# A change to a kernel

A Trainium2 kernel in raw Bass. Each change is traced through the code before it is run; then its result is given, and at the end why.

## The inputs

From the reference program:

~~~python
D_MODEL = 1024
BATCH = 1
SEQ = 512
DEPTH = 2
CHUNK = 64
N_META = 16
D_FF = 2816
N_BRANCH = 3
BRANCH_W = 512
RW_HEADS = 8
RW_HEAD = 64
RW_LORA_W = 64
RW_LORA_A = 64
RW_LORA_G = 128
RW_COLS = 3 * BRANCH_W + RW_LORA_W + RW_LORA_A + RW_LORA_G
RW_GN_EPS = 64e-5
ML_HEADS = 4
ML_HEAD = 128
ML_CONV = 4
ML_CHUNK = 64
ML_COLS = 4 * BRANCH_W + 2 * ML_HEADS
DSA_HEADS = 8
DSA_HEAD = 64
DSA_LATENT = 128
IDX_HEADS = 8
IDX_HEAD = 64
TOPK_MAX = 256
QBLOCK = 128
DSA_COLS = BRANCH_W + DSA_LATENT + IDX_HEADS * IDX_HEAD + IDX_HEAD + IDX_HEADS
GATE_COLS = N_BRANCH * D_MODEL
N_IN = RW_COLS + ML_COLS + DSA_COLS + GATE_COLS
NORM_EPS = 1e-6
kernel_name = "hybrid_rwkv7_mlstm_dsa_macaron_encoder"
_drawn_inputs = setup_inputs
def setup_inputs(seed: int = 0) -> dict:
    key = jax.random.key(seed)
    ks = iter(jax.random.split(key, 32))
    f32 = jnp.float32
    def nrm(shape, scale):
        return jax.random.normal(next(ks), shape, f32) * scale
    return {
        "x": nrm((BATCH, SEQ, D_MODEL), 1.0),
        "meta_tokens": nrm((N_META, D_MODEL), 1.0),
        "norm_gain": 1.0 + nrm((DEPTH, 6, D_MODEL), 0.02),
        "ffn_w_in": nrm((DEPTH, 2, D_MODEL, 2 * D_FF), D_MODEL ** -0.5),
        "ffn_w_out": nrm((DEPTH, 2, D_FF, D_MODEL), D_FF ** -0.5),
        "w_in": nrm((DEPTH, D_MODEL, N_IN), D_MODEL ** -0.5),
        "rw_mu": jax.random.uniform(next(ks), (DEPTH, RW_COLS), f32),
        "rw_w0": jnp.linspace(-6.5, -1.5, BRANCH_W, dtype=f32) + nrm((DEPTH, BRANCH_W), 0.1),
        "rw_w_up": nrm((DEPTH, RW_LORA_W, BRANCH_W), RW_LORA_W ** -0.5),
        "rw_a0": nrm((DEPTH, BRANCH_W), 0.1),
        "rw_a_up": nrm((DEPTH, RW_LORA_A, BRANCH_W), RW_LORA_A ** -0.5),
        "rw_g_up": nrm((DEPTH, RW_LORA_G, BRANCH_W), RW_LORA_G ** -0.5),
        "rw_k_k": 0.85 + nrm((DEPTH, BRANCH_W), 0.02),
        "rw_k_a": 1.0 + nrm((DEPTH, BRANCH_W), 0.02),
        "rw_r_k": nrm((DEPTH, RW_HEADS, RW_HEAD), 0.1),
        "rw_gn_gain": 1.0 + nrm((DEPTH, BRANCH_W), 0.02),
        "rw_gn_bias": nrm((DEPTH, BRANCH_W), 0.02),
        "ml_conv_w": nrm((DEPTH, ML_CONV, 2 * BRANCH_W), ML_CONV ** -0.5),
        "ml_conv_b": nrm((DEPTH, 2 * BRANCH_W), 0.02),
        "ml_i_bias": nrm((DEPTH, ML_HEADS), 0.1),
        "ml_f_bias": jnp.linspace(3.0, 6.0, ML_HEADS, dtype=f32) + nrm((DEPTH, ML_HEADS), 0.1),
        "ml_norm_gain": 1.0 + nrm((DEPTH, BRANCH_W), 0.02),
        "dsa_kv_norm": 1.0 + nrm((DEPTH, DSA_LATENT), 0.02),
        "dsa_w_uk": nrm((DEPTH, DSA_HEADS, DSA_HEAD, DSA_LATENT), DSA_HEAD ** -0.5),
        "dsa_w_uv": nrm((DEPTH, DSA_HEADS, DSA_LATENT, DSA_HEAD), DSA_LATENT ** -0.5),
        "w_branch": nrm((DEPTH, N_BRANCH, BRANCH_W, D_MODEL), BRANCH_W ** -0.5),
        "w_out": nrm((DEPTH, D_MODEL, D_MODEL), D_MODEL ** -0.5),
    }
def setup_inputs(seed=0):
    import zlib
    import numpy as np
    out = dict(_drawn_inputs(seed))
    spreads = {}
    factors = {'rw_k_k': 3.073,
     'rw_gn_gain': 2.938,
     'ml_conv_b': 2.812,
     'ml_i_bias': 64.0,
     'ml_norm_gain': 2.836,
     'dsa_kv_norm': 3.766}
    for name, (base, spread) in spreads.items():
        noise = np.random.default_rng([zlib.crc32(name.encode()), seed]).standard_normal(out[name].shape)
        drawn = base * np.exp(spread * noise) if base else spread * noise
        out[name] = __import__('jax').numpy.asarray(drawn.astype(out[name].dtype))
    for name, factor in factors.items():
        out[name] = (out[name] * factor).astype(out[name].dtype)
    return out
~~~

## The kernel

This version passes the check below. Parts that the changes do not touch are left out, as marked.

~~~python
import math
from contextlib import ExitStack
import numpy as np
import concourse.bass as bass
from concourse import mybir
F32 = mybir.dt.float32
F32R = mybir.dt.float32r
ALU = mybir.AluOpType
ACT = mybir.ActivationFunctionType
AX = mybir.AxisListType.X
ds = bass.ds
P = 128
D_MODEL, SEQ, N_META, DEPTH, D_FF = 1024, 512, 16, 2, 2816
T = SEQ + N_META
H2 = T // 2
KD = D_MODEL // P
# ... lines 17 to 21 left out
C_KIDX = C_DSA + BW + P + 512
C_GATE = C_KIDX + 64 + 8
# ... lines 24 to 33 left out
G_NORM, G_CONVW, G_CONVB, G_MU, G_W0, G_A0, G_KK, G_KA, G_RK, G_GG, G_GB, G_MLN, G_KVN = (
    0, 48, 80, 88, 102, 106, 110, 114, 118, 122, 126, 130, 134)
G_END = 135
# ... lines 37 to 41 left out
ST_ = [(s, min(P, T - s)) for s in range(0, T, P)]
# ... lines 43 to 56 left out
def build_program(nc, x, meta_tokens, norm_gain, ffn_w_in, ffn_w_out, w_in, rw_mu, rw_w0, rw_w_up,
# ... lines 58 to 61 left out
    with ctx:
# ... lines 63 to 67 left out
        def S(name):
            if name not in named:
                if len(named) == len(signals):
                    signals.append(sem(f"signal{len(signals)}"))
                named[name] = signals[len(named)]
            return named[name]
        def sb(stack, name, shape, dt=F32, side="left"):
            names[name] = names.get(name, 0) + 1
            return stack.enter_context(nc.sbuf_tensor(f"{name}_{names[name]}", shape, dt, side=side))
        PS = ctx.enter_context(nc.psum_tensor("PS", [P, 8, 512], F32))
# ... lines 78 to 83 left out
        ones = sb(ctx, "ones", [P, P])
# ... lines 85 to 89 left out
        prm = sb(ctx, "prm", [P, G_END])
# ... lines 91 to 232 left out
                self.rq = sb(st, "rq", [P, 2, 8])
# ... lines 234 to 268 left out
            def column_sums(self, src, first, last):
                for j, (t0, n) in enumerate(ST_):
                    ins = nc.tensor.matmul(self.sums[0:n, 64 * j:64 * j + 64], src[:, t0:t0 + n], ones[:, 0:64],
                                           start=first and j == 0, stop=last, skip_group_check=True)
                return ins
# ... lines 274 to 331 left out
                    v.sem_inc(S("sums_read"), 1)
# ... lines 333 to 361 left out
        class Out:
# ... lines 363 to 378 left out
            def add(self, v):
# ... lines 380 to 385 left out
        def phase_ffn(hh, hl, l, which, pre, gain):
            with ExitStack() as st:
# ... lines 388 to 397 left out
                first = [(t, k0) for k0 in (0, 4) for t in range(2)] + [(t, k0) for t in (2, 3) for k0 in (0, 4)]
# ... lines 399 to 401 left out
                with nc.Block() as block:
# ... lines 403 to 488 left out
                    def _(act):
# ... lines 490 to 494 left out
                        def silu(i, j):
                            act.wait_ge(S("gate_out"), 2 * i + j + 1)
                            nc.scalar.activation(sg[:, j], sg[:, j], ACT.Silu).then_inc(act_evac, 1)
# ... lines 498 to 552 left out
        def phase_merge(gates, y_of, mh, ml, l, gain, st):
# ... lines 554 to 562 left out
            units = [("b", 0, m, 0) for m in range(KD)]
# ... lines 564 to 574 left out
            with nc.Block() as block:
                @block.sync
                def _(sp):
                    for u, (kind, s, m, k0) in enumerate(units):
                        if u >= R:
                            sp.wait_ge(S("split"), u - R + 1)
                        src = (wb[:, 4 * s:4 * s + 4, m * P:(m + 1) * P] if kind == "b" else
# ... lines 582 to 623 left out
                def _(pe):
                    for u, (kind, s, m, k0) in enumerate(units):
                        pe.wait_ge(S("split"), u + 1)
                        n, q = (s - 1) * KD + m, s * KD + m
                        if kind == "g":
                            if k0 == 0 and n >= 2:
                                pe.wait_ge(act_evac, n - 1)
                            dst, x, high_, low_, nk = gate_ps(n), k0, uh, ul, KD
                        elif kind == "b":
                            if q >= 2:
                                pe.wait_ge(S("multiplied"), q - 1)
                            dst, x, high_, low_, nk = branch_ps(q), 0, yh, yl, 4
                        else:
# ... lines 637 to 643 left out
                            dst, x, high_, low_, nk = PS[:, 2 * (m % 4):2 * (m % 4) + 2, 0:H2], k0, mh, ml, KD
# ... lines 645 to 658 left out
                def _(v):
                    own = Chain(v, dve_own)
                    tt = nc.vector.tensor_tensor
# ... lines 662 to 713 left out
        def phase_rwkv(pj, pj_dsa, tok, y_of, l, st):
            s1, s2, s3, s4 = (sb(st, f"rw_s{i}", [P, 4, T]) for i in range(4))
            gup = sb(st, "gup", [P, BW])
            rq = sb(st, "rw_rq", [P, 8 * len(ST_)])
# ... lines 718 to 722 left out
            def widen(wide, name):
                for m in range(4):
                    nc.vector.tensor_copy(
                        wide[:, m].rearrange("p j (b n) -> p j b n", b=2),
                        rq[:].rearrange("p (j c) -> p j c", c=8)[:, :, 2 * m:2 * m + 2].unsqueeze(3)
                        .broadcast_to([P, len(ST_), 2, 64])).then_inc(S(name), 1)
# ... lines 729 to 747 left out
            def put(act, i, ps):
# ... lines 749 to 762 left out
            with nc.Block() as block:
                @block.sync
                def _(sp):
                    for u in range(dense.RING):
                        dense.load(sp, u)
                    for dst, src in ((lora[0:64], rw_w_up), (lora[64:P], rw_a_up), (gup[:], rw_g_up)):
                        sp.dma_start(dst, src[ds(l, 1)].rearrange("a k n -> (a k) n")).then_inc(loaded, 16)
# ... lines 770 to 782 left out
                def _(v):
# ... lines 784 to 789 left out
                    def mix(i):
                        t = ORDER[i]
                        v.wait_ge(S("d_out"), i + 1)
# ... lines 793 to 795 left out
                        v.sem_inc(S("mixed"), 1)
# ... lines 797 to 811 left out
                    nc.vector.reciprocal(rq[:], rq[:]).then_inc(S("kappa_recip"), 1)
# ... lines 813 to 815 left out
                    for m in range(4):
# ... lines 817 to 819 left out
                        v.sem_inc(S("kappa_scaled"), 1)
# ... lines 821 to 830 left out
                    v.sem_inc(S("kh_used"), 1)
# ... lines 832 to 841 left out
                def _(act):
                    def sigmoid(i):
                        act.wait_ge(S("lora"), i + 1)
                        m = i % 4
                        dst, c = (s1[:, m], G_W0) if i < 4 else (a_[:, m], G_A0)
                        nc.scalar.activation(halves(dst), slot(i), ACT.Sigmoid, bias=col(c, m)
                                             ).then_inc(S("sigmoid"), 1)
                    def decay(dst, src, scale):
                        nc.scalar.activation(dst, src, ACT.Exp, scale=scale).then_inc(S("decays"), 1)
# ... lines 851 to 858 left out
                    nc.scalar.activation(th[0:64], pj[0:64, T_WA], ACT.Tanh).then_inc(S("th"), 1)
# ... lines 860 to 890 left out
                    nc.scalar.activation(rq[:], rq[:], ACT.Sqrt).then_inc(S("kappa_rsqrt"), 1)
# ... lines 892 to 899 left out
                def _(pe):
# ... lines 901 to 908 left out
                    def spread_out(m):
# ... lines 910 to 942 left out
                    pe.wait_ge(S("d_out"), dense.tiles)
# ... lines 944 to 971 left out
            flat = lambda t: t.rearrange("p a n -> p (a n)")
# ... lines 973 to 975 left out
            with nc.Block() as block:
                @block.vector
                def _(v):
                    own = Chain(v, dve_own)
                    tt = nc.vector.tensor_tensor
                    def add_inputs(p, c):
# ... lines 982 to 984 left out
                        tt(state[:], sps, nn[:, c], ALU.add).then_inc(S("state"), 1)
                    nc.vector.memset(state[:], 0.0).then_inc(S("state"), 1)
                    for g in range(NG):
# ... lines 988 to 1000 left out
                        v.sem_inc(S("powers"), 1)
# ... lines 1002 to 1004 left out
                        v.sem_inc(S("powers"), 1)
# ... lines 1006 to 1014 left out
                        v.sem_inc(S("powers"), 1)
                        v.wait_ge(S("last_factor"), g + 1)
                        tt(zb[:], zps, za[:], ALU.add).then_inc(S("inverse"), 1)
# ... lines 1018 to 1027 left out
                        v.sem_inc(S("transfer_out"), 1)
# ... lines 1029 to 1065 left out
                def _(pe):
                    def both(dst, lhs, rhs, start=True, stop=True):
                        for sl in PAR:
                            last = nc.tensor.matmul(dst(sl), lhs(sl), rhs(sl), start=start, stop=stop,
                                                    skip_group_check=True)
                        return last
# ... lines 1072 to 1159 left out
            with nc.Block() as block:
# ... lines 1161 to 1164 left out
                def _(v):
# ... lines 1166 to 1184 left out
                    def gated(m):
                        v.wait_ge(S("joined"), m + 1)
                        v.wait_ge(S("gates"), m + 1)
                        stt(out=halves(y[:, m]), in0=halves(y[:, m]), scalar=col(G_GB, m), in1=pair(G_PAIR[m]),
                            op0=ALU.add, op1=ALU.mult).then_inc(S("gated"), 1)
                    bonus_terms(0)
                    for m in range(4):
                        v.wait_ge(S("sum_y"), m + 1)
                        stt(out=halves(y[:, m]), in0=pair(m), scalar=-1.0 / 64, in1=halves(y[:, m]),
                            op0=ALU.mult, op1=ALU.add).then_inc(S("centred"), 1)
# ... lines 1195 to 1199 left out
                    nc.vector.reciprocal(rq[:], rq[:]).then_inc(S("var_recip"), 1)
# ... lines 1201 to 1212 left out
                def _(act):
# ... lines 1214 to 1217 left out
                    nc.scalar.activation(rq[:], rq[:], ACT.Sqrt).then_inc(S("var_rsqrt"), 1)
                @block.tensor
                def _(pe):
                    def sums(src, weights, q, name):
                        for a in range(2):
                            last = nc.tensor.matmul(pair(q)[:, a], weights, src[:, a * H2:(a + 1) * H2],
                                                    start=True, stop=True)
                        last.then_inc(S(name), 1)
# ... lines 1226 to 1235 left out
                    def spread_out(m):
# ... lines 1237 to 1267 left out
        class Dense:
            UK, RING = 4, 3
# ... lines 1270 to 1289 left out
            def load(self, sp, u):
                r, (t, k0) = u % self.RING, self.order[u]
                if u >= self.RING:
                    sp.wait_ge(S("d_split"), u - self.RING + 1)
# ... lines 1294 to 1296 left out
            def high(self, act, u):
                r = u % self.RING
                act.wait_ge(landed[r], self.arrivals[u])
                if u >= self.RING:
                    act.wait_ge(S("d_unit"), u - self.RING + 1)
                nc.scalar.activation(self.WH[:, r], self.W[:, r], ACT.Copy).then_inc(S("d_high"), 1)
# ... lines 1303 to 1331 left out
            def blocks(self, pe, n):
                for i in range(self.given, self.given + n):
                    u = i // self.UK
                    t, k0 = self.order[u]
                    if i % self.UK == 0:
                        pe.wait_ge(S("d_split"), u + 1)
                        if k0 == 0 and self.freed[t]:
                            pe.wait_ge(S("d_out"), self.freed[t])
                    self.product(u, i % self.UK)
                self.given += n
            def after(self, act, given, whole=True):
                while whole and KD * (self.emptied + 1) <= given:
                    t = self.emptied
                    act.wait_ge(S("d_unit"), self.per * (t + 1))
                    bank = self.bank[t]
                    self.put(act, t, PS[:, bank:bank + 2, 0:H2]).then_inc(S("d_out"), 1)
                    self.emptied += 1
                while self.split < min(self.units, given // self.UK + self.RING):
                    self.high(act, self.split)
                    self.split += 1
        def phase_dsa(pj, tok, pj_ml, y_of, l, st):
# ... lines 1353 to 1367 left out
            flat = lambda b: PS[:, b:b + 2].rearrange("p a n -> p (a n)")
            ckv = pj[:, CKV]
            NQ = len(QT)
            put = lambda act, t, ps: nc.scalar.activation(halves(pj_ml[:, t]), ps, ACT.Copy)
            dense = Dense(st, w_in[ds(l, 1)].rearrange("a (k p) n -> p (a k) n", p=P),
                          [((0, RW_COLS + P * t, P),) for t in range(16)], put, (6,))
            START = (8, 4, 4)
            TWO, THREE = ((2, 2), (2, 2)), ((1, 2), (1, 2), (1, 1))
            PER_STEP = (TWO + THREE + TWO + TWO + THREE + TWO + TWO) * 2 + ((0, 0),) * H
# ... lines 1377 to 1386 left out
            with nc.Block() as block:
# ... lines 1388 to 1397 left out
                def _(pe):
# ... lines 1399 to 1420 left out
                    def turn(j, hd):
# ... lines 1422 to 1426 left out
                        if hd == 0 and j == NQ - 1:
                            pe.wait_ge(S("d_out"), dense.tiles)
                        for m in range(j + 1):
                            k0, kn = QT[m]
                            dst = meta(j)[:, 0:n] if m == 0 else PS[0:kn, 4, (m - 1) * P:(m - 1) * P + n]
                            last = nc.tensor.transpose(dst, lg[0:n, e % 3, k0:k0 + kn], ident[0:n, 0:n])
                        last.then_inc(S("probs_turned"), 1)
                    def values(j, a):
# ... lines 1435 to 1439 left out
                        for m in range(j + 1):
                            k0, kn = QT[m]
                            for b in range(2):
                                hd = 2 * a + b
                                last = nc.tensor.matmul(PS[64 * b:64 * b + 64, 5, 0:n], vh[0:kn, m, 64 * hd:64 * hd + 64],
                                                        pt[0:kn, b, m, 0:n], start=m == 0, stop=m == j,
                                                        skip_group_check=True)
# ... lines 1447 to 1493 left out
                def _(act):
# ... lines 1495 to 1528 left out
                    def values_out(j, a):
                        t0, n = QT[j]
                        act.wait_ge(S("value_made"), j * H // 2 + a + 1)
                        nc.scalar.activation(y_of[2][:, a, t0:t0 + n], PS[:, 5, 0:n], ACT.Copy).then_inc(S("y"), 1)
# ... lines 1533 to 1572 left out
                def _(v):
                    own = Chain(v, dve_own)
                    assert TOPK == 16 * H
                    def scores(j):
                        n, nk = QT[j][1], sum(QT[j])
                        for hd in range(H):
                            s, q = (j - 1) * H + hd, hd % 2
                            v.wait_ge(S("relu"), s + 1)
                            if hd == 0:
                                own(nc.vector.tensor_scalar(score[0:n, 0:nk], relu[0:n, q, 0:nk], wi[0:n, j, hd:hd + 1],
                                                            None, ALU.mult))
                            else:
                                own(nc.vector.scalar_tensor_tensor(
                                    out=score[0:n, 0:nk], in0=relu[0:n, q, 0:nk], scalar=wi[0:n, j, hd:hd + 1],
                                    in1=score[0:n, 0:nk], op0=ALU.mult, op1=ALU.add))
                            v.sem_inc(S("scored"), 1)
                        own(nc.vector.memset(score[0:64, nk - 64:nk], FILL))
# ... lines 1590 to 1607 left out
                    for j, (t0, n) in enumerate(QT):
# ... lines 1609 to 1612 left out
                        def maxima(hd):
# ... lines 1614 to 1618 left out
                            own(nc.vector.tensor_tensor_reduce(
                                out=lg[0:n, q, 0:nk], in0=flat(2 * (hd % 2))[0:n, 0:nk], in1=bias[0:n, j % 2, 0:nk],
                                scale=1.0, scalar=TAKEN, op0=ALU.add, op1=ALU.max, accum_out=stat[0:n, q, 0:1]))
                            v.sem_inc(S("logits_out"), 1)
                            own(nc.vector.tensor_scalar(stat[0:n, q, 1:2], stat[0:n, q, 0:1], -1.0, None, ALU.mult))
                            v.sem_inc(S("max"), 1)
                        maxima(0)
                        maxima(1)
                        for hd in range(H):
# ... lines 1628 to 1637 left out
                            dense.lows(v, dense.RING + (given_after[e - 1] if e else sum(START)) // dense.UK)
                        if more:
                            nk1 = sum(QT[j + 1])
                            b1 = bias[:, (j + 1) % 2]
                            own(nc.vector.tensor_scalar(b1[:, 0:nk1], score[:, 0:nk1], TAKEN, NEG,
                                                        ALU.not_equal, ALU.mult))
                            own(nc.vector.memset(b1[0:64, nk1 - 64:nk1], NEG))
        def phase_mlstm(pj, tok, gates, y_of, l, st):
            H = 4
            MQ, MK, MV, MO = 0, 4, 8, 12
# ... lines 1648 to 1659 stand in the diff
            rq = sb(st, "ml_rq", [P, 4 * len(ST_)])
            flat = lambda b: PS[:, b:b + 2].rearrange("p a n -> p (a n)")
# ... lines 1662 to 1687 stand in the diff
                    for c, src in enumerate((ml_i_bias, ml_f_bias)):
                        sp.dma_start(ibf[:, c:c + 1], src[ds(l, 1)].rearrange("a h -> h a")).then_inc(loaded, 16)
                    for u in range(dense.units):
                        dense.load(sp, u)
                @block.tensor
                def _(pe):
                    def scores(e):
                        hd, i = steps[e]
                        s0, n = ST_[i]
                        if e >= 2:
                            pe.wait_ge(S("weighed"), e - 1)
# ... lines 1699 to 1728 stand in the diff
                            last = nc.tensor.matmul(flat(H_SPREAD[hd])[:, t0:t0 + n],
                                                    rq[0:n, 4 * j + hd:4 * j + hd + 1].broadcast_to([n, P]),
                                                    ident[0:n, 0:n], start=True, stop=True)
                        last.then_inc(S("h_spread"), 1)
                    for g in range(2):
                        for j, (t0, n) in enumerate(QT):
                            b, c = (1, 0) if j == 4 else (0, t0)
                            last = nc.tensor.transpose(PS[0:4, 2 * g + b, c:c + n], tok[0:n, j, 8 + 4 * g:12 + 4 * g],
                                                       ident[0:n, 0:n])
                    last.then_inc(S("gates_turned"), 1)
                    for j, (t0, n) in enumerate(ST_):
                        if j >= 2:
                            pe.wait_ge(S("v_out"), j - 1)
                        for m in range(4):
                            last = nc.tensor.transpose(PS[0:n, 4 + j % 2, m * P:(m + 1) * P],
                                                       pj[:, MV + m, t0:t0 + n], ident[:])
                        last.then_inc(S("v_turned"), 1)
                    dense.blocks(pe, START[0])
                    pe.wait_ge(S("a"), 1)
                    for j, (t0, n) in enumerate(ST_):
                        last = nc.tensor.transpose(PS[0:n, 0, 4 * j:4 * j + 4], tmp4[:, t0:t0 + n], ident[0:4, 0:4])
                    last.then_inc(S("a_turned"), 1)
                    dense.blocks(pe, START[1])
                    pe.wait_ge(S("m"), 1)
                    for hd in range(H):
# ... lines 1754 to 1789 stand in the diff
                @block.gpsimd
                def _(g):
                    lowered = 0
                    while lowered < dense.RING + sum(START) // dense.UK:
                        dense.low(g, lowered)
                        lowered += 1
# ... lines 1796 to 1802 stand in the diff
                            dense.low(g, lowered)
                            lowered += 1
                @block.vector
# ... lines 1806 to 1825 stand in the diff
                        for c0, c1, b in ((0, 400, 0), (400, T, 1)):
                            last = nc.vector.tensor_scalar(dst[:, c0:c1], PS[0:4, 2 * g + b, 0:c1 - c0],
# ... lines 1828 to 1834 stand in the diff
                    own(nc.vector.tensor_tensor_scan(bsum[:], one4, gf[:], 0.0, ALU.mult, ALU.add))
                    own(nc.vector.tensor_tensor(tmp4[:], gi[:], bsum[:], ALU.subtract))
                    v.sem_inc(S("a"), 1)
                    own(nc.vector.tensor_tensor_scan(msum[:], tmp4[:], tmp4[:], 0.0, ALU.max, ALU.max))
                    own(nc.vector.tensor_tensor(bsum[:], bsum[:], msum[:], ALU.add))
                    own(nc.vector.tensor_scalar(msum[:], msum[:], -1.0, None, ALU.mult))
                    v.sem_inc(S("m"), 1)
                    own(nc.vector.tensor_scalar(bsum[:], bsum[:], -1.0, 85.0, ALU.mult, ALU.min))
                    v.sem_inc(S("floor_log"), 1)
                    v.wait_ge(S("a_turned"), 1)
                    for j, (t0, n) in enumerate(ST_):
                        last = nc.vector.tensor_copy(at[0:n, j], PS[0:n, 0, 4 * j:4 * j + 4])
                    own(last)
# ... lines 1848 to 1869 stand in the diff
                        own(tt(f, f, d, ALU.max))
                        own(nc.vector.tensor_scalar(d, d, -1.0, None, ALU.mult))
                        own(tt(d, f, d, ALU.max))
                        own(nc.vector.reciprocal(d, d))
                        own(nc.vector.tensor_scalar(r, r, 1.0 / P, None, ALU.mult))
                        own(tt(r, r, d, ALU.mult))
                        own(tt(r, r, d, ALU.mult))
                        own(nc.vector.tensor_scalar(r, r, EPS, None, ALU.add))
                        own(nc.vector.reciprocal(r, r))
                        v.sem_inc(S("h_recip"), 1)
                    def factor(hd):
                        r = rq[:, hd::4]
                        tt(r, r, den[:, hd::4], ALU.mult).then_inc(S("factor"), 1)
                    def normalized(hd):
                        v.wait_ge(S("h_spread"), hd + 1)
                        own(tt(hy[:, hd], hy[:, hd], flat(H_SPREAD[hd])[:, 0:T], ALU.mult))
                        v.wait_ge(S("o_gate"), 1)
                        nc.vector.scalar_tensor_tensor(
# ... lines 1888 to 1914 stand in the diff
                    normalized(0)
                    read_sums(H - 1)
                    normalizer(H - 1)
                    normalized(1)
                    v.wait_ge(S("h_rsqrt"), 2)
# ... lines 1920 to 1923 left out
                def _(act):
                    own = Chain(act, act_own)
                    def v_out(j):
                        n = ST_[j][1]
                        act.wait_ge(S("v_turned"), j + 1)
                        nc.scalar.activation(vt[0:n, j], PS[0:n, 4 + j % 2, :], ACT.Copy).then_inc(S("v_out"), 1)
                    def silu(m):
                        act.wait_ge(S("convolved"), m + 1)
                        at_ = (MQ, MK)[m % 2] + m // 2
                        nc.scalar.activation(cv[:, at_], cv[:, at_], ACT.Silu).then_inc(S("silu"), 1)
                    v_out(0)
                    v_out(1)
                    dense.after(act, 0)
                    v_out(2)
                    v_out(3)
                    v_out(4)
                    act.wait_ge(S("gates_in"), 1)
                    own(nc.scalar.activation(msum[:], gf[:], ACT.Abs))
                    own(nc.scalar.activation(msum[:], msum[:], ACT.Exp, scale=-1.0))
# ... lines 1943 to 1961 stand in the diff
                        act.wait_ge(S("h_recip"), count)
                        r = rq[:].rearrange("p (j h) -> p j h", h=H)[:, :, first:last]
                        nc.scalar.activation(r, r, ACT.Sqrt).then_inc(S("h_rsqrt"), 1)
# ... lines 1965 to 1984 stand in the diff
                phase(st, *args)
            clear()
        run(phase_start)
        with nc.Fori(0, DEPTH) as l:
            def ffn(which, gain):
# ... lines 1990 to 1994 left out
            with ExitStack() as outer:
# ... lines 1996 to 1998 left out
                with ExitStack() as late:
                    with ExitStack() as front:
                        pj_dsa = sb(front, "pj_dsa", [P, 10, T])
                        with ExitStack() as st:
                            pj = sb(st, "pj_rw", [P, 14, T])
                            phase_rwkv(pj, pj_dsa, tok, y_of, l, st)
# ... lines 2005 to 2027 left out
def kernel(**inputs):
# ... lines 2029 to 2032 left out
    for name in _INS:
        a = np.ascontiguousarray(inputs[name])
        arrays[f"in_{name}"] = a
        args.append(nc.dram_tensor(f"in_{name}", a.shape, mybir.dt.from_np(a.dtype), kind="ExternalInput").ap())
    args.append(nc.dram_tensor("out_0", (1, SEQ, D_MODEL), F32, kind="ExternalOutput").ap())
# ... lines 2038 to 2040 left out
~~~

## The check

Each version is built for the chip and then run in the instruction-level simulator with its race detector on. The run must end, and the outputs must be finite and agree with the reference within bounds. A version can fail by a data race, a semaphore race, a deadlock, NaN or inf, wrong values, a read of memory that it has not written, or a refusal by the build. The simulator fills memory that was never written with NaN and refuses most reads of bytes that still belong to an earlier tile.

## Change 1, to the kernel above

~~~diff
--- before.py
+++ after.py
@@ -1648,12 +1648,14 @@
             NS = len(ST_)
             cv = sb(st, "cv", [P, 8, T])
             vt = sb(st, "vt", [P, NS, BW])
-            gi, gf, bsum, msum, tmp4 = (sb(st, n, [4, T]) for n in ("gi", "gf", "bsum", "msum", "tmp4"))
+            bsum, msum, tmp4 = (sb(st, n, [4, T]) for n in ("bsum", "msum", "tmp4"))
+            weights = sb(st, "weights", [P, T])
+            dd = sb(st, "dd", [P, 3, T])
+            gi, gf = weights[0:4], dd[0:4, 2]
             one4 = ones[0:4, 0:1].broadcast_to([4, T])
             ibf = sb(st, "ibf", [4, 2])
             at = sb(st, "at", [P, NS, 4])
             nmb = sb(st, "nmb", [P, H, T])
-            dd = sb(st, "dd", [P, 2, T])
             ss = sb(st, "ss", [P, 2, T])
             den, floor = (sb(st, n, [P, 4 * len(ST_)]) for n in ("den", "floor"))
             hq = cv[:, MQ:MQ + 4]
@@ -1662,26 +1664,23 @@
             hy = y_of[1]
             put = lambda act, t, ps: nc.scalar.activation(halves(gates[:, t]), ps, ACT.Copy)
             dense = Dense(st, w_in[ds(l, 1)].rearrange("a (k p) n -> p (a k) n", p=P),
-                          [((0, C_GATE + P * t, P),) for t in range(KD)], put, (6, 2, 6, 6, 6, 6, 6, 6))
+                          [((0, C_GATE + P * t, P),) for t in range(KD)], put, (6, 2, 6, 2, 6, 2, 6, 6))
             steps = [(hd, i) for hd in range(H) for i in range(NS)]
-            first = lambda e: steps[e][1] == 0
-            final = lambda e: steps[e][1] == NS - 1
-            START = (8, 10)
-            PER_STEP = (2, 2, 2, 1, 1) * 3 + (1, 1, 1, 1, 0)
-            BETWEEN = (2, 4)
-            given = []
-            for e in range(len(steps)):
-                given.append((given[-1] if e else sum(START)) + PER_STEP[e]
-                             + (sum(BETWEEN) if e and first(e) else 0))
+            START = (16, 6, 34)
+            PER_STEP = (2, 2, 2, 1, 1) + (0,) * (len(steps) - NS)
+            given = [sum(START) + sum(PER_STEP[0:e + 1]) for e in range(len(steps))]
             assert given[-1] == KD * dense.tiles
-            sums = PS[:, 5, 64:64 + 4 * NS]
-            hsums = PS[:, 5, 128:128 + 4 * NS]
+            SHIFT = 512 - P
+            out_bank = lambda hd: 4 + 2 * (hd % 2)
+            sums = lambda hd: PS[:, out_bank(hd), 64:64 + 4 * NS]
+            hsums = lambda hd: PS[:, out_bank(hd), 128:128 + 4 * NS]
+            shifted = lambda b: flat(b)[:, SHIFT:SHIFT + T]
             pair = lambda b: PS[:, b:b + 2, 0:H2]
-            SPREAD = (4, 2, 0, 0)
-            H_SPREAD = (0, 2, 6, 4)
+            SPREAD = (4, 0, 4, 0)
+            H_SPREAD = (0, 2, 4, 6)
             rest = ST_[-1][1]
             def spans(j0):
-                return ((j0, 512), (512, T)) if j0 < 512 else ((512, T),)
+                return ((0, P), (P, T)) if j0 == 0 else ((j0, T),)
             with nc.Block() as block:
                 @block.sync
                 def _(sp):
@@ -1699,30 +1698,33 @@
                         if i == 0:
                             pe.wait_ge(S("silu"), 2 * hd + 2)
                         for j0, j1 in spans(s0):
-                            last = nc.tensor.matmul(flat(2 * (e % 2))[0:n, j0:j1], cv[:, MK + hd, s0:s0 + n],
+                            last = nc.tensor.matmul(shifted(2 * (e % 2))[0:n, j0:j1], cv[:, MK + hd, s0:s0 + n],
                                                     cv[:, MQ + hd, j0:j1], start=True, stop=True)
                         last.then_inc(S("scores"), 1)
                     def values(e):
                         hd, i = steps[e]
                         s0, n = ST_[i]
                         pe.wait_ge(S("weighed"), e + 1)
-                        if i == 0 and hd:
-                            pe.wait_ge(S("sums_read"), hd)
+                        if i == 0 and hd == 1:
+                            pe.wait_ge(S("d_out"), dense.tiles)
+                        if i == 0 and hd >= 2:
+                            pe.wait_ge(S("sums_read"), hd - 1)
                         for j0, j1 in spans(s0):
-                            nc.tensor.matmul(
-                                flat(4)[:, j0:j1], vt[0:n, i, hd * P:(hd + 1) * P], ss[0:n, e % 2, j0:j1],
-                                start=i == 0, stop=i == (NS - 1 if j0 == 512 else NS - 2), skip_group_check=True)
-                        for j in range(i, NS):
-                            t0, m = ST_[j]
-                            last = nc.tensor.matmul(sums[0:m, 4 * j + hd:4 * j + hd + 1], ss[0:n, e % 2, t0:t0 + m],
-                                                    ones[0:n, 0:1], start=False, stop=j == i, skip_group_check=True)
+                            last = nc.tensor.matmul(
+                                shifted(out_bank(hd))[:, j0:j1], vt[0:n, i, hd * P:(hd + 1) * P], ss[0:n, e % 2, j0:j1],
+                                start=i == 0, stop=i == NS - 1 or j1 == P, skip_group_check=True)
                         last.then_inc(S("summed"), 1)
+                    def column_sums(dst, src, hd, name):
+                        for j, (t0, n) in enumerate(ST_):
+                            last = nc.tensor.matmul(dst[0:n, 4 * j + hd:4 * j + hd + 1], src[:, t0:t0 + n],
+                                                    ones[:, 0:1], start=True, stop=True, skip_group_check=True)
+                        last.then_inc(S(name), 1)
+                    def weight_sums(hd):
+                        pe.wait_ge(S("weights"), NS * (hd + 1))
+                        column_sums(sums(hd), weights, hd, "weight_sums")
                     def square_sums(hd):
                         pe.wait_ge(S("h_squares"), hd + 1)
-                        for j, (t0, n) in enumerate(ST_):
-                            last = nc.tensor.matmul(hsums[0:n, 4 * j + hd:4 * j + hd + 1], hq[:, hd, t0:t0 + n],
-                                                    ones[:, 0:1], start=True, stop=True, skip_group_check=True)
-                        last.then_inc(S("h_sums"), 1)
+                        column_sums(hsums(hd), hq[:, hd], hd, "h_sums")
                     def spread_factor(hd):
                         pe.wait_ge(S("factor"), hd + 1)
                         for j, (t0, n) in enumerate(ST_):
@@ -1754,36 +1756,36 @@
                         if hd == 0:
                             pe.wait_ge(S("v_out"), NS)
                         if hd == 1:
-                            pe.wait_ge(S("d_out"), 2)
-                        if hd == 2:
                             pe.wait_ge(S("a_out"), 1)
-                        if hd == 3:
-                            pe.wait_ge(S("spread_out"), 3)
+                        if hd >= 2:
+                            pe.wait_ge(S("spread_out"), hd - 1)
                         for a in range(2):
                             last = nc.tensor.matmul(pair(SPREAD[hd])[:, a], sel[0:4, hd],
                                                     msum[:, a * H2:(a + 1) * H2], start=True, stop=True)
                         last.then_inc(S("spread"), 1)
+                    dense.blocks(pe, START[2])
                     pe.wait_ge(S("floor_exp"), 1)
+                    pe.wait_ge(S("spread_out"), H)
                     for j, (t0, n) in enumerate(ST_):
                         last = nc.tensor.transpose(PS[0:n, 4, 4 * j:4 * j + 4], bsum[:, t0:t0 + n], ident[0:4, 0:4])
                     last.then_inc(S("floor"), 1)
-                    pe.wait_ge(S("spread_out"), H)
                     scores(0)
                     pe.wait_ge(S("floor_out"), 1)
                     for e, (hd, i) in enumerate(steps):
-                        if not final(e):
+                        if e == 0:
+                            pe.wait_ge(S("d_out"), 6)
+                        if e + 1 < len(steps):
                             scores(e + 1)
                         dense.blocks(pe, PER_STEP[e])
                         values(e)
-                        if final(e) and hd < H - 1:
-                            dense.blocks(pe, BETWEEN[0])
-                            square_sums(hd)
-                            dense.blocks(pe, BETWEEN[1])
-                            scores(e + 1)
+                        if hd and i == 0:
+                            weight_sums(hd - 1)
+                        if hd and i == 1:
+                            square_sums(hd - 1)
+                    weight_sums(H - 1)
                     spread_factor(0)
                     square_sums(H - 1)
                     spread_factor(1)
-                    pe.wait_ge(S("d_out"), dense.tiles)
                     spread_factor(2)
                     pe.wait_ge(S("sums_read"), H)
                     spread_factor(3)
@@ -1796,7 +1798,7 @@
                     for e, (hd, i) in enumerate(steps):
                         s0, n = ST_[i]
                         g.wait_ge(S("decay_exp"), e + 1)
-                        d = dd[0:n, e % 2, s0:s0 + n]
+                        d = dd[0:n, e % 3, s0:s0 + n]
                         g.affine_select(out=d, in_=d, compare_op=ALU.is_ge, fill=0.0, base=0, pattern=[[1, n]],
                                         channel_multiplier=-1).then_inc(S("decay"), 1)
                         while lowered < min(dense.units, dense.RING + (given[e - 1] if e else sum(START)) // dense.UK):
@@ -1806,20 +1808,17 @@
                 def _(v):
                     own = Chain(v, dve_own)
                     tt = nc.vector.tensor_tensor
-                    def convolve(m, taps):
-                        for back in taps:
-                            if back == 0:
-                                own(nc.vector.tensor_scalar(
-                                    cv[:, m], pj[:, m], prm[:, G_CONVW + 24 + m:G_CONVW + 25 + m],
-                                    prm[:, G_CONVB + m:G_CONVB + m + 1], ALU.mult, ALU.add))
-                                continue
+                    def convolve(m):
+                        own(nc.vector.tensor_scalar(
+                            cv[:, m], pj[:, m], prm[:, G_CONVW + 24 + m:G_CONVW + 25 + m],
+                            prm[:, G_CONVB + m:G_CONVB + m + 1], ALU.mult, ALU.add))
+                        for back in (1, 2, 3):
                             c = G_CONVW + 8 * (3 - back) + m
                             own(nc.vector.scalar_tensor_tensor(
                                 out=cv[:, m, back:T], in0=pj[:, m, 0:T - back], scalar=prm[:, c:c + 1],
                                 in1=cv[:, m, back:T], op0=ALU.mult, op1=ALU.add))
-                        if taps[-1] == 3:
-                            v.sem_inc(S("convolved"), 1)
-                    convolve(MQ, (0, 1, 2, 3))
+                        v.sem_inc(S("convolved"), 1)
+                    convolve(MQ)
                     v.wait_ge(loaded, 32)
                     v.wait_ge(S("gates_turned"), 1)
                     for g, dst in ((1, gf), (0, gi)):
@@ -1828,7 +1827,7 @@
                                                            ibf[:, g:g + 1], None, ALU.add)
                         own(last)
                         v.sem_inc(S("gates_in"), 1)
-                    convolve(MK, (0, 1, 2, 3))
+                    convolve(MK)
                     v.wait_ge(S("softplus"), 1)
                     own(nc.vector.tensor_scalar(gf[:], gf[:], 0.0, None, ALU.min))
                     own(nc.vector.tensor_tensor(gf[:], gf[:], msum[:], ALU.subtract))
@@ -1848,22 +1847,26 @@
                     v.sem_inc(S("a_out"), 1)
                     for t in (den, floor, rq):
                         own(nc.vector.memset(t[:], 1.0))
+                    for hd in range(1, H):
+                        convolve(MQ + hd)
+                        convolve(MK + hd)
                     def decay(e):
                         hd, i = steps[e]
                         s0, n = ST_[i]
-                        if e >= 2:
-                            v.wait_ge(S("weighed"), e - 1)
+                        if e >= 3:
+                            v.wait_ge(S("weighed"), e - 2)
                         if i == 0:
                             v.wait_ge(S("spread_out"), hd + 1)
-                        nc.vector.tensor_scalar(dd[0:n, e % 2, s0:T], nmb[0:n, hd, s0:T], at[0:n, i, hd:hd + 1], 0.0,
+                        nc.vector.tensor_scalar(dd[0:n, e % 3, s0:T], nmb[0:n, hd, s0:T], at[0:n, i, hd:hd + 1], 0.0,
                                                 ALU.add, ALU.min).then_inc(S("decay_log"), 1)
                     def both(dst, src, hd):
                         nc.vector.tensor_copy(dst[:, hd:16:4], src[:, hd:16:4])
                         own(nc.vector.tensor_copy(dst[0:rest, 16 + hd:17 + hd], src[0:rest, 16 + hd:17 + hd]))
                     def read_sums(hd):
+                        v.wait_ge(S("weight_sums"), hd + 1)
                         v.wait_ge(S("h_sums"), hd + 1)
-                        both(den, sums, hd)
-                        both(rq, hsums, hd)
+                        both(den, sums(hd), hd)
+                        both(rq, hsums(hd), hd)
                         v.sem_inc(S("sums_read"), 1)
                     def normalizer(hd):
                         d, f, r = den[:, hd::4], floor[:, hd::4], rq[:, hd::4]
@@ -1888,27 +1891,31 @@
                             out=hy[:, hd], in0=hy[:, hd], scalar=prm[:, G_MLN + hd:G_MLN + hd + 1], in1=pj[:, MO + hd],
                             op0=ALU.mult, op1=ALU.mult)
                     decay(0)
+                    decay(1)
                     v.wait_ge(S("floor"), 1)
                     nc.vector.tensor_copy(floor[:, 0:16], PS[:, 4, 0:16])
                     own(nc.vector.tensor_copy(floor[0:rest, 16:20], PS[0:rest, 4, 16:20]))
                     v.sem_inc(S("floor_out"), 1)
                     for e, (hd, i) in enumerate(steps):
-                        if e + 1 < len(steps):
-                            decay(e + 1)
+                        if e + 2 < len(steps):
+                            decay(e + 2)
                         s0, n = ST_[i]
                         v.wait_ge(S("decay"), e + 1)
                         v.wait_ge(S("scores"), e + 1)
                         if e >= 2:
                             v.wait_ge(S("summed"), e - 1)
                         nc.vector.scalar_tensor_tensor(
-                            out=ss[0:n, e % 2, s0:T], in0=flat(2 * (e % 2))[0:n, s0:T], scalar=P ** -0.5,
-                            in1=dd[0:n, e % 2, s0:T], op0=ALU.mult, op1=ALU.mult).then_inc(S("weighed"), 1)
-                        if hd < H - 1 and not final(e):
-                            convolve((MQ if i < 2 else MK) + hd + 1, (0, 1) if i % 2 == 0 else (2, 3))
-                        if hd and i == 0:
+                            out=ss[0:n, e % 2, s0:T], in0=shifted(2 * (e % 2))[0:n, s0:T], scalar=P ** -0.5,
+                            in1=dd[0:n, e % 3, s0:T], op0=ALU.mult, op1=ALU.mult).then_inc(S("weighed"), 1)
+                        if i:
+                            v.wait_ge(S("weighed"), e + 1)
+                            v.wait_ge(S("weights"), e)
+                            tt(weights[0:n, s0:T], weights[0:n, s0:T], ss[0:n, e % 2, s0:T], ALU.add
+                               ).then_inc(S("weights"), 1)
+                        if hd and i == 2:
+                            read_sums(hd - 1)
+                        if hd and i == 3:
                             normalizer(hd - 1)
-                        if final(e) and hd < H - 1:
-                            read_sums(hd)
                     v.wait_ge(S("h_rsqrt"), 1)
                     for hd in range(H - 1):
                         factor(hd)
@@ -1943,19 +1950,24 @@
                     own(nc.scalar.activation(msum[:], msum[:], ACT.Ln, bias=1.0))
                     act.sem_inc(S("softplus"), 1)
                     dense.after(act, 4)
-                    silu(0)
-                    silu(1)
+                    nc.scalar.activation(pj[:, MO:MO + 4], pj[:, MO:MO + 4], ACT.Sigmoid).then_inc(S("o_gate"), 1)
                     dense.after(act, 8)
                     dense.after(act, 12)
                     act.wait_ge(S("floor_log"), 1)
                     nc.scalar.activation(bsum[:], bsum[:], ACT.Exp).then_inc(S("floor_exp"), 1)
-                    dense.after(act, sum(START))
+                    dense.after(act, 16)
                     for hd in range(H):
                         act.wait_ge(S("spread"), hd + 1)
                         nc.scalar.activation(halves(nmb[:, hd]), pair(SPREAD[hd]), ACT.Copy).then_inc(S("spread_out"), 1)
+                    dense.after(act, 20)
+                    dense.after(act, 24)
+                    for m in range(8):
+                        dense.after(act, 24 + 4 * m)
+                        silu(m)
+                    dense.after(act, sum(START))
                     def sums_out(hd):
                         act.wait_ge(S("summed"), NS * (hd + 1))
-                        nc.scalar.activation(hy[:, hd], flat(4)[:, 0:T], ACT.Copy).then_inc(S("sums_out"), 1)
+                        nc.scalar.activation(hy[:, hd], shifted(out_bank(hd)), ACT.Copy).then_inc(S("sums_out"), 1)
                         act.wait_ge(S("sums_out"), hd + 1)
                         nc.scalar.activation(hq[:, hd], hy[:, hd], ACT.Square).then_inc(S("h_squares"), 1)
                     def root(first, last, count):
@@ -1965,20 +1977,19 @@
                     for e, (hd, i) in enumerate(steps):
                         s0, n = ST_[i]
                         act.wait_ge(S("decay_log"), e + 1)
-                        nc.scalar.activation(dd[0:n, e % 2, s0:T], dd[0:n, e % 2, s0:T], ACT.Exp
+                        nc.scalar.activation(dd[0:n, e % 3, s0:T], dd[0:n, e % 3, s0:T], ACT.Exp
                                              ).then_inc(S("decay_exp"), 1)
+                        if i == 1:
+                            if hd:
+                                act.wait_ge(S("weight_sums"), hd)
+                            act.wait_ge(S("weighed"), e)
+                            nc.scalar.activation(weights[:], ss[:, (e - 1) % 2], ACT.Copy).then_inc(S("weights"), 1)
+                            if hd:
+                                sums_out(hd - 1)
                         if e:
                             dense.after(act, given[e - 1])
-                        if final(e) and hd < H - 1:
-                            sums_out(hd)
-                            dense.after(act, given[e] + BETWEEN[0])
-                            silu(2 * hd + 2)
-                            silu(2 * hd + 3)
-                            dense.after(act, given[e] + sum(BETWEEN))
-                    nc.scalar.activation(pj[:, MO:MO + 4], pj[:, MO:MO + 4], ACT.Sigmoid).then_inc(S("o_gate"), 1)
                     root(0, H - 1, H - 1)
                     sums_out(H - 1)
-                    dense.after(act, given[-1])
                     root(H - 1, H, H)
         def run(phase, *args):
             with ExitStack() as st:
~~~

### Trace

1. Diff, in order.
   - Buffers: `weights` [P,T] is new. `dd` grows to three slots. `gi` becomes `weights[0:4]` and `gf` becomes `dd[0:4, 2]`.
   - Dense gate tiles: the bank tuple becomes (6,2,6,2,6,2,6,6). `START` is (16, 6, 34), `PER_STEP` sums to 8, and `BETWEEN` is gone.
   - PSUM views: `out_bank`, per-head `sums`/`hsums`, `shifted`, new `SPREAD`, `H_SPREAD` and `spans`.
   - PE: new `values`, `weight_sums`, `square_sums`, waits on `d_out`, and a moved `spread_out` wait.
   - GpSimd: `e % 3`; its first loop is unchanged text under a new `START`.
   - VectorE: whole `convolve`, `decay` two ahead, `weights` sum, moved `read_sums` and `normalizer`.
   - ScalarE: sigmoid and all `silu` moved early, new `after` calls, the copy into `weights`, `sums_out` at `i == 1`.

2. Space. `gi` and `gf` took 2112 bytes each per partition. `weights` adds 2112 and the third `dd` slot adds 2112. The sum is unchanged.

3. Aliases `gi` and `gf`. VectorE writes them, ScalarE reads `gf` before `softplus`, and VectorE reads both before `v.sem_inc(S("a"), 1)`. `decay(2)` overwrites slot 2 later on VectorE, after the `own` chain. `weights` is first overwritten at e=1, after `act.wait_ge(S("weighed"), e)`. Both close.

4. Shifted banks. `SHIFT` = 384. `shifted(b)` covers flat columns 384 to 911. Span (0,128) is 384..511, in bank b. Span (128,528) is 512..911, 400 columns in bank b+1. No matmul crosses a bank. For i=1..4 the spans are (128,528), (256,528), (384,528) and (512,528), all in bank b+1. The sums at columns 64..83 and 128..147 of bank b are disjoint from 384..511. A `start=True` there clears bits of bank b, but bank b receives only the i=0 product, so no later accumulation is lost.

5. The `weights` semaphore. For head 0: ScalarE's copy at e=1 makes 1; VectorE waits 1, 2, 3, 4 and makes 2, 3, 4, 5. PE `weight_sums(0)` waits 5. For head 1 the copy at e=6 waits `weight_sums` >= 1 and makes 6, and VectorE waits 6. The two incrementing engines are ordered. The copy takes all 128 partitions of the i=0 `ss`, fully written. `ss` slot reuse: the copy of slot (e-1)%2 is finished by `v.wait_ge(S("weights"), e)` before step e+1 writes that slot. This closes.

6. `dd` rotation. `decay(e)` waits `weighed` >= e-2, the count of step e-3, the last reader of that slot. At step e >= 1 the call `decay(e+2)` waits e, the count of step e-1. This closes.

7. Output banks. Head 2 reuses bank 4 after `sums_read` >= 1. That follows `weight_sums` and `h_sums` of head 0, and `h_sums` follows `sums_out(0)`. Head 1 uses banks 6 and 7 after `d_out` >= `dense.tiles`. The `scores` for e=1 use banks 2 and 3 after `d_out` >= 6, which covers tile 5. These close.

8. Early PE order. Does tile 1 start in banks 2 and 3 while the turned gates are still there? The gate transposes write `PS[0:4, 2 * g + b, c:c + n]`, so g=1 lies in banks 2 and 3. VectorE reads them for `gf` from `PS[0:4, 2 * g + b, 0:c1 - c0]`, after `convolve(MQ)` and `gates_turned`. PE then runs the v transposes into banks 4 and 5 and `dense.blocks(pe, START[0])`. Formerly that was 8 blocks, tile 0 only, in bank 6; tile 1 followed `pe.wait_ge(S("a"), 1)`, which VectorE signals after reading the gates. Now it is 16 blocks, so blocks 8 to 15 are tile 1, `bank` 2, before the wait for `a`.

9. Is there an indirect order? The waits ahead of block 8 (u=2, k0=0) are `d_split` >= 3 and, if `self.freed[t]` is nonzero, `d_out`. No earlier tile occupies bank 2, so a previous-user count is zero; the lines that set `freed` are left out. `d_split` for unit 2 comes from GpSimd's `low(2)`, fed by ScalarE's `high(2)`. `dense.after(act, 0)` runs `high` for units 0, 1 and 2 (bound 0 // 4 + 3 = 3), ahead of `act.wait_ge(S("gates_in"), 1)`. The v transposes wait on `v_out`, also ScalarE only. Unit 3's `high` does follow `gates_in`, in `dense.after(act, 4)`, but unit 2 is the first to write bank 2. No printed wait leads from VectorE's gate read to PE's write.

10. Consequence. PE writes banks 2 and 3, columns 0..263, over all partitions including 0..3, with VectorE's read of partitions 0..3 unordered. The Trainium skill's PSUM page says a TensorE write and a VectorE read of one bank and quadrant at once raise a collision, and that software must guard by bank and quadrant. Timing may favour the read, but nothing enforces it.

11. GpSimd's first loop: `while lowered < dense.RING + sum(START) // dense.UK`. RING is 3, `sum(START)` is 56, 56 // 4 = 14, so the bound is 17. Units are 64 / 4 = 16. Formerly 18 // 4 + 3 = 7. The loop has no `min(dense.units, ...)`, unlike the later one, so `dense.low(g, 16)` is called for a unit that does not exist. The body of `low` is left out. `high` is capped at 16 by `after`, so a wait for a seventeenth `d_high` could never be met; GpSimd would then stop before its first `affine_select` and VectorE would stay at `v.wait_ge(S("decay"), e + 1)`. An index of `order` would instead fail in Python.

12. Remaining PE and ScalarE progress. `START[1]` takes blocks 16..21, with highs fed by `after(act, 12)` and `after(act, 16)`. The four spreads alternate banks 4 and 0, the last two behind `spread_out`. The next 34 blocks end at 56 and are fed by `after` up to 52 and 56. `silu(m)` needs `convolved`, which VectorE completes before `decay(0)`. No cycle here apart from step 11.

13. Weighing. Two faults stand. The unordered bank 2 access comes first in the phase: PE reaches tile 1 long before the state-mixing loop needs GpSimd's `affine_select`. The extra `low(16)` stops the run later, or ends the build if `low` indexes by unit. A race detector that follows ordering should report the gate banks first. The forecast is a data race in PSUM banks 2 and 3, with a hang as the main alternative.

Verdict before the run: it fails with a data race (chance of passing: 3 in 100).

### Result

The version failed with a data race.

~~~text
PsumBankConflict: PSUM bank conflict (core 0): PE WRITE(PS) and the earlier DVE READ(PS) both use PSUM bank 2, partitions 0-31, and nothing orders them: the earlier instruction is DVE instruction #876 and engine PE is only synchronized with DVE instructions through #871.
Prior Instruction I-12664 : DVE TensorScalarPtr wait:S[signal1]>=1 out=[dt.float32@dd_1_set+1056:[[1584, 4], [1, 400]]] in=[dt.float32@PS_set+1024:[[4096, 4], [1, 400]], dt.float32@ibf_1_set+1:[[2, 4], [1, 1]]] op0=AluOpType.add reverse0=False op1=AluOpType.bypass reverse1=False apply_transpose=False is_tensor_scalar_addr=False is_scalar_tensor_tensor=False is_tensor_tensor_scan=False negate_second_output=False 
Current Instruction I-12026 :  PE Matmult wait:S[signal0]>=3 out=[dt.float32@PS_set+1024:[[4096, 128], [1, 264]]] in=[dt.float32r@u_high_1_set:[[4224, 128], [1, 264]], dt.float32r@dW_high_3_set+1024:[[1536, 128], [1, 128]]] start_tensor_calc=True stop_tensor_calc=False tile_size=(128, 128) tile_position=(0, 0) 
~~~

## Trying a fix

Steps 8 to 10 found this: PE Matmult I-12026 opens tile 1 in bank 2 over DVE's unordered `gf` read I-12664. PE needs `gates_in` before block 8. Step 11's bound needs its cap; the last `sums_out` lacks order against `weight_sums(H - 1)` in bank 6.

~~~diff
--- before.py
+++ after.py
@@ -1746,5 +1746,7 @@
                                                        pj[:, MV + m, t0:t0 + n], ident[:])
                         last.then_inc(S("v_turned"), 1)
-                    dense.blocks(pe, START[0])
+                    dense.blocks(pe, KD)
+                    pe.wait_ge(S("gates_in"), 1)
+                    dense.blocks(pe, START[0] - KD)
                     pe.wait_ge(S("a"), 1)
                     for j, (t0, n) in enumerate(ST_):
@@ -1793,5 +1795,5 @@
                 def _(g):
                     lowered = 0
-                    while lowered < dense.RING + sum(START) // dense.UK:
+                    while lowered < min(dense.units, dense.RING + sum(START) // dense.UK):
                         dense.low(g, lowered)
                         lowered += 1
@@ -1990,4 +1992,5 @@
                             dense.after(act, given[e - 1])
                     root(0, H - 1, H - 1)
+                    act.wait_ge(S("weight_sums"), H)
                     sums_out(H - 1)
                     root(H - 1, H, H)
~~~

The first `gates_in` follows both `gf` reads and needs no dense block, so the new PE wait closes banks 2 and 3 without a cycle. The cap stops at `low(15)`. The ScalarE wait puts the last bank 6 read after `weight_sums(3)`, which needs only `weights` 20. Left-out lines of `low` and the accumulation checks remain the risk, as does a further hidden ordering fault. Chance of passing: 80 in 100.

The patched version passed the check.

The run confirms the three hunks together, in the simulator and not on a chip; none was tested alone, so the cap and the ScalarE wait are not proven needed. The first hunk cures the race with no excess order, giving up only the overlap of tile 1 with VectorE up to the end of the `gf` read. The forecast's "needs only `weights` 20" is false: in PE order `weight_sums(3)` also stands behind `square_sums(2)`, which waits for `h_squares` 3. ScalarE raises that count in `sums_out(2)`, ahead of the new wait, so no cycle arises.

## Why change 1 failed

TensorE and VectorE must be ordered by bank and quadrant; the message and the Trainium skill's PSUM page say so. The page says hardware does not arbitrate: an overlap raises an error and can spoil the read, and a PE write landing first would replace gate values, so a chip run can go wrong. Before, `START = (8, 10)` kept tile 1 behind the wait for `a`, signalled after both gate groups were read.

The trace in hindsight. The forecast of a data race in the gate banks was right. Steps 8 and 9 decided it, and the printed wait >= 3 fits step 9.

Step 12 is false in "highs fed by `after(act, 12)` and `after(act, 16)`": blocks 16 to 21 use units 4 and 5, released by `after(act, 8)` (8 // 4 + 3 = 5) and `after(act, 12)` (6). Its "up to 52 and 56" is too late in the same way: blocks 22 to 55 use units up to 13, and `after(act, 44)` (44 // 4 + 3 = 14) releases the last of them.

Step 13 is false in "Two faults stand": a third is printed. `sums_out(H - 1)` reads bank 6 without waiting for `weight_sums(H - 1)`, which writes it; the patched version adds `act.wait_ge(S("weight_sums"), H)`. No run reported it.

Step 11's bound of 17 against 16 units is right, and the patched version caps it. The program was built, so the Python failure is ruled out; no run showed the hang. Steps 9 and 11 partly rested on left-out lines (`freed`, `low`).

To carry over. When a schedule change moves matmul blocks ahead of a wait, list the banks those blocks write and check that another wait still orders them against every read or write by VectorE or ScalarE in the same bank and quadrant. Check the last iteration of a rotated loop for the same order between a PSUM copy and sums written to its bank.
